# Two-block transformer forward pass with adaptive norms, gated recurrence and softmax attention

A Trainium2 kernel in raw Bass, and a series of changes to it. Each change is traced through the code, then its result is given.

The kernel records the work of each engine in a `Queue` and replays the five queues as parallel instruction streams. Every `do` adds one to its engine's own semaphore and returns a mark, the pair of semaphore and count; `wait` emits a wait only when that queue has not yet waited for as high a count. Weight chunks are loaded through four raw slots and most are split into high and low F32R parts in three slots, and `mm3` multiplies them with three matmuls per tile. `take` rotates the PSUM banks in a group of three and a group of five and makes PE wait for the bank's last readers. Most SBUF buffers are placed by `area` at fixed offsets and share bytes over time, so the marks, together with the order inside each queue, must order one use after another.

## The inputs

The reference program's inputs, by name, type and shape:

~~~text
x: float32 [1, 256, 1024]
c: float32 [1, 1024]
ctx: float32 [1, 256, 1024]
c_ctx: float32 [1024]
ada_w: float32 [1, 1024, 6144]
ada_b: float32 [1, 6144]
norm1_g: float32 [1, 1024]
w_in: float32 [1, 1024, 5120]
hg_lb: float32 [2, 512]
hg_onorm_g: float32 [1, 512]
w_a: float32 [1, 512, 1024]
w_b: float32 [1, 512, 1024]
w_out: float32 [1, 1024, 1024]
norm2_g: float32 [1, 1024]
ffn_up: float32 [1, 1024, 5632]
ffn_conv_w: float32 [1, 3, 3, 5632]
ffn_conv_b: float32 [1, 5632]
ffn_down: float32 [1, 2816, 1024]
final_g: float32 [1024]
norm1_g_2: float32 [1, 1024]
w_in_2: float32 [1, 1024, 2560]
q_norm_g_2: float32 [1, 64]
k_norm_g_2: float32 [1, 64]
rel_bias_2: float32 [1, 8, 257]
conv_w_2: float32 [1, 3, 256]
pool_w_2: float32 [1, 4, 64, 64]
pool_scale_2: float32 [1, 256]
w_out_2: float32 [1, 1024, 1024]
norm2_g_2: float32 [1, 1024]
w_mlp1_2: float32 [1, 1024, 4096]
w_mlp2_2: float32 [1, 4096, 1024]
~~~

## The kernel

This version passes the check below. Parts that the changes do not touch are left out, as marked.

~~~python
import numpy as np
import concourse.bass as bass
from concourse import mybir
F32 = mybir.dt.float32
F32R = mybir.dt.float32r
U8 = mybir.dt.uint8
ALU = mybir.AluOpType
ACT = mybir.ActivationFunctionType
AX = mybir.AxisListType
P = 128
T = 256
D = 1024
KT = D // P
NH = 4
CH = 2048
NRAW, NHI = 4, 3
EPS = 1e-6
LEVELS = [1, 2, 4, 8, 16, 32, 64]
HORDER = [0, 2, 4, 6, 1, 3, 5, 7]
VEC = {}
_at = 0
for _n, _w in [("norm1_g", 8), ("ada_b", 48), ("hg_lb", 8), ("onorm", 4), ("norm2_g", 8), ("conv_b", 44),
# ... lines 23 to 26 left out
NV = _at
CON = {}
# ... lines 29 to 32 left out
NC = _at
class Queue:
    def __init__(self, sem):
        self.sem, self.count, self.ops, self.seen = sem, 0, [], {}
    def wait(self, *marks):
        for sem, value in marks:
            if self.seen.get(sem.name, 0) < value:
                self.seen[sem.name] = value
                self.ops.append(lambda e, s=sem, v=value: e.wait_ge(s, v))
    def do(self, fn):
        self.count += 1
        self.ops.append(lambda e, f=fn: f(e).then_inc(self.sem, 1))
        return self.sem, self.count
    def go(self, fn):
        self.ops.append(fn)
    def replay(self, e):
        for op in self.ops:
            op(e)
def chunk_plan():
# ... lines 52 to 60 left out
    for n, item in enumerate(main):
        plan.append(item)
        if 9 <= n < 21 or 40 <= n < 44:
            plan.append(side.pop(0))
    return plan + side
def build(nc, io):
    sems = []
    def sem(name):
        s = nc.alloc_semaphore(name)
        sems.append(s)
        return s
    PE, SC, VE, PO, SY = (Queue(sem(n)) for n in ("pe_done", "act_done", "dve_done", "pool_done", "sp_done"))
    start = 16512
    cursor = [start]
    def place(name, shape, dt, offset):
        return nc.alloc_sbuf_tensor_at(name, shape, dt, offset=offset)
    def keep(name, shape, dt=F32):
        size = int(np.prod(shape[1:])) * (1 if dt == U8 else 4)
        t = place(name, shape, dt, cursor[0])
        cursor[0] += (size + 31) // 32 * 32
        return t
# ... lines 82 to 84 left out
    XR = keep("XR", [P, KT, T])
    con = keep("con", [P, NC])
    masks = keep("masks", [P, len(LEVELS), P], U8)
    vec = keep("vec", [P, NV])
    CB = keep("CB", [P, D])
    RS = keep("RS", [P, 512])
# ... lines 91 to 93 left out
    MOD = keep("MOD", [P, 16, 2])
    A1 = keep("A1", [P, KT, 2])
    MODX = keep("MODX", [P, 32])
    A2 = keep("A2", [P, KT])
    LBE = keep("LBE", [P, 8])
    LBM = keep("LBM", [P, 4])
    LB = keep("LB", [P, 4])
    LB1 = keep("LB1", [P, 4])
    MX = keep("MX", [P, 16])
    SM = keep("SM", [P, 16])
    base = cursor[0]
    def area(name, shape, kb, dt=F32):
        return place(name, shape, dt, base + int(kb * 1024))
    def v(name, i=0, n=None):
        a, w = VEC[name]
        return vec[:, a + i:a + i + (w if n is None else n)]
    def c(name):
        a, w = CON[name]
        return con[:, a:a + w]
    ident = c("ident")
    bank = [nc.alloc_psum_tensor(f"bank{i}", [P, 512], F32) for i in range(8)]
    freed = {i: [] for i in range(8)}
    turn = {"g": 0, "m": 0}
    def take(kind):
        b = turn[kind] % 3 if kind == "g" else 3 + turn[kind] % 5
        turn[kind] += 1
        PE.wait(*freed[b])
        freed[b] = []
        return b
    s_in = sem("inputs")
    n_in = [0]
    def load(eng, dst, src):
        n_in[0] += 16
        eng.go(lambda e: e.dma_start(dst, src).then_inc(s_in, 16))
    load(SC, vec[:, :], io["vec"])
    load(SC, con[:, :], io["con"])
    load(SC, masks[:, :, :], io["masks"])
    CX = area("CX", [P, KT, T], 32)
    load(SY, XR[:, :, :], io["xT"])
    load(SY, CX[:, :, :], io["ctxT"])
    load(SC, CB[:, :], io["c_row"].to_broadcast([P, D]))
    inputs = (s_in, n_in[0])
    plan = chunk_plan()
    s_raw = [sem(f"raw{i}") for i in range(NRAW)]
    n_raw = [0] * NRAW
    arrived, raw_free = {}, {}
    split_hi, split_lo = {}, {}
    hi_free = {}
    order = {}
    for n, (name, i, cols) in enumerate(plan):
        order[(name, i)] = n
    slot_of = {}
    nsplit = [0]
    issued = [0]
    prepped = [0]
    def issue_loads(upto):
        while issued[0] < min(upto, len(plan)):
            n = issued[0]
            name, i, cols = plan[n]
            s = n % NRAW
            if n >= NRAW:
                SY.wait(*raw_free[n - NRAW])
            SY.go(lambda e, s=s, name=name, i=i, cols=cols:
                  e.dma_start(raw[s][:, 0:cols], io[name][i]).then_inc(s_raw[s], 16))
            n_raw[s] += 16
            arrived[n] = (s_raw[s], n_raw[s])
            issued[0] += 1
    def lo_engine(name, i):
        if name == "w_in":
            return PO if i >= 2 else VE
        if name in ("ffn_up", "w_a", "w_b"):
            return PO
        return VE
    def prep(n):
# ... lines 168 to 189 left out
        L = lo_engine(name, i)
# ... lines 191 to 195 left out
    def prep_upto(n):
        while prepped[0] <= min(n, len(plan) - 1):
            prep(prepped[0])
            prepped[0] += 1
    side_done = {}
    def chunk(name, i):
        n = order[(name, i)]
        look = n + 2
        while look < len(plan) and plan[look][0] == "ada_hi":
            look += 1
        prep_upto(look)
        PE.wait(split_hi[n], split_lo[n])
        s = slot_of[n]
        return s, whi[s], wlo[s]
    def chunk_done(s, mark):
        hi_free[s] = [mark]
    def mm3(out, h, l, col, xh, xl, first, last, tell=False):
        PE.go(lambda e: e.matmul(out, h[:, col:col + P], xh, start=first, stop=False))
        PE.go(lambda e: e.matmul(out, h[:, col:col + P], xl, start=False, stop=False))
        op = lambda e: e.matmul(out, l[:, col:col + P], xh, start=False, stop=last)
        return PE.do(op) if last or tell else PE.go(op)
    m_ones = PO.do(lambda e: e.memset(ones[:, :], 1.0))
    m_eps = PO.do(lambda e: e.memset(eps[:, :], EPS))
    one128 = ones[:, 0:P]
    issue_loads(NRAW)
    HN = area("HN", [P, 2, KT, T], 72)
    H1h = area("H1h", [P, 2, KT, T], 0, F32R)
    H1l = area("H1l", [P, 2, KT, T], 16, F32R)
    SC.wait(inputs, m_eps)
    VE.wait(inputs)
    PE.wait(inputs, m_ones)
    sq = [SC.do(lambda e: e.activation(HN[:, 0, :, :], XR[:, :, :], ACT.Square)),
          VE.do(lambda e: e.tensor_tensor(HN[:, 1, :, :], CX[:, :, :], CX[:, :, :], ALU.mult))]
    PE.wait(*sq)
    b = take("m")
    for k in range(KT):
        op = lambda e, k=k, b=b: e.matmul(bank[b][:, :], one128, HN[:, :, k, :], start=k == 0, stop=k == KT - 1)
        m = PE.do(op) if k == KT - 1 else PE.go(op)
    sums = m
    def rstd(b, cols, n, out, after):
        SC.wait(after)
        m = SC.do(lambda e: e.activation(out[:, 0:cols], bank[b][:, 0:cols], ACT.Sqrt, bias=eps[:, 0:1],
                                         scale=1.0 / n))
        freed[b].append(m)
        VE.wait(m)
        return VE.do(lambda e: e.reciprocal(out[:, 0:cols], out[:, 0:cols]))
    c2 = SC.do(lambda e: e.activation(C2[:, :, :], v("c2").rearrange("p (k j) -> p k j", j=2), ACT.Silu))
    c_row_ready = SC.do(lambda e: e.activation(CB[:, :], CB[:, :], ACT.Silu))
    rs = rstd(b, 512, D, RS, sums)
    VE.wait(rs, sums)
    hn = [VE.do(lambda e: e.tensor_tensor(HN[:, 0, :, :], XR[:, :, :],
                                          RS[:, 0:T].unsqueeze(1).to_broadcast([P, KT, T]), ALU.mult)),
          VE.do(lambda e: e.tensor_tensor(HN[:, 1, :, :], CX[:, :, :],
                                          RS[:, T:2 * T].unsqueeze(1).to_broadcast([P, KT, T]), ALU.mult))]
    lbr = v("hg_lb").rearrange("p (r h) -> p r h", r=2)
    LBE2 = LBE[:, :].rearrange("p (r h) -> p r h", r=2)
    m = VE.do(lambda e: e.tensor_tensor(LBM[:, :], lbr[:, 0, :], lbr[:, 1, :], ALU.max))
    VE.wait(m)
    m = VE.do(lambda e: e.tensor_tensor(LBE2, lbr, LBM[:, :].unsqueeze(1).to_broadcast([P, 2, 4]), ALU.subtract))
    SC.wait(m)
    m = SC.do(lambda e: e.activation(LBE[:, :], LBE[:, :], ACT.Exp))
    VE.wait(m)
    m = VE.do(lambda e: e.tensor_tensor(LBM[:, :], LBE2[:, 0, :], LBE2[:, 1, :], ALU.add))
    VE.wait(m)
    m = VE.do(lambda e: e.reciprocal(LBM[:, :], LBM[:, :]))
    VE.wait(m)
    m = VE.do(lambda e: e.tensor_tensor(LB[:, :], LBE2[:, 0, :], LBM[:, :], ALU.mult))
    VE.wait(m)
    lb_ready = VE.do(lambda e: e.tensor_scalar(LB1[:, :], LB[:, :], -1.0, 1.0, ALU.mult, ALU.add))
    PE.wait(c2)
    bm = take("m")
    modp = bank[bm][:, 0:32].rearrange("p (f j) -> p f j", j=2)
    for i in range(8):
# ... lines 269 to 271 left out
        for f in range(2):
            for k in range(KT):
                op = lambda e, r=r, f=f, k=k, i=i: e.matmul(
                    modp[:, 2 * i + f, :], r[:, (f * KT + k) * P:(f * KT + k + 1) * P], C2[:, k, :],
                    start=k == 0, stop=k == KT - 1)
                m = PE.do(op) if f == 1 and k == KT - 1 else PE.go(op)
        raw_free[n] = [m]
        issue_loads(n + NRAW + 1)
# ... lines 280 to 286 left out
    m = VE.do(lambda e: e.scalar_tensor_tensor(
        A1[:, :, :], MOD[:, 8:16, :], 1.0, v("norm1_g").unsqueeze(2).to_broadcast([P, KT, 2]), ALU.add, ALU.mult))
    VE.wait(m, *hn)
    hs = []
    for k in range(KT):
# ... lines 292 to 304 left out
    F = area("F", [P, 2, 2, NH, T], 32)
    K = area("K", [P, 2, 2, NH, T], 48)
    VT = area("VT", [P, 2, NH, T], 64)
# ... lines 308 to 310 left out
    for i in range(6):
        s, h, l = chunk("w_in", i)
        for j in range(2):
            b = take("g")
            for k in range(KT):
                if i == 0 and j == 0:
                    PE.wait(his[k], h1[k])
                m = mm3(bank[b][:, :].rearrange("p (x t) -> p x t", x=2), h, l, (j * KT + k) * P,
                        H1h[:, :, k, :], H1l[:, :, k, :], k == 0, k == KT - 1)
            if j == 1:
                chunk_done(s, m)
            f = 2 * i + j
            d, head = f // 4, f % 4
            src = bank[b][:, :].rearrange("p (x t) -> p x t", x=2)
            SC.wait(m)
            if d == 2:
                a = SC.do(lambda e, src=src, head=head: e.activation(VT[:, :, head, :], src, ACT.Copy))
                vt_ready.append(a)
            else:
                SC.wait(*hn)
                a = SC.do(lambda e, src=src, d=d, head=head: e.activation(F[:, :, d, head, :], src, ACT.Sigmoid))
                VE.wait(a, lb_wait)
                f_ready[d].append(VE.do(lambda e, d=d, head=head: e.tensor_scalar(
                    F[:, :, d, head, :], F[:, :, d, head, :], LB1[:, head:head + 1], LB[:, head:head + 1],
                    ALU.mult, ALU.add)))
            freed[b].append(a)
    h1c_done = m
    XS = area("XS", [P, 2, NH, T], 72)
    xs1 = [PO]
    PO.wait(h1[-1], his[-1])
    m_xs = [PO.do(lambda e: e.memset(XS[:, 0, :, T - 1:T], 1.0)), PO.do(lambda e: e.memset(XS[:, 1, :, 0:1], 1.0))]
    kk = {}
    for x in (1, 0):
        for d in range(2):
            VE.wait(f_ready[d][-1])
# ... lines 346 to 359 left out
    Q = area("Q", [P, NH, T], 96)
    FU = area("FU", [P, NH, T], 76)
    SG = area("SG", [P, NH, T], 88)
    GA = area("GA", [P, 2 * NH, T], 8)
    GB = area("GB", [P, 2 * NH, T], 24)
    QF = area("QF", [P, 2, NH, T], 40)
    A = area("A", [P, 2, NH, T], 56)
    VX = area("VX", [P, 2, NH, P], 68)
    KS = area("KS", [P, NH, T], 72)
    KTT = area("KTT", [P, 2, 2, NH, P], 80)
    VC = area("VC", [P, 2, NH, P], 88)
    ST = area("ST", [P, 2, NH, P], 92)
# ... lines 372 to 376 left out
    ON = area("ON", [P, NH, T], 64)
# ... lines 378 to 380 left out
    MGl = area("MGl", [P, KT, T], 16, F32R)
    def pair(name, i, xh, xl, nk=KT, ready=()):
        s, h, l = chunk(name, i)
        b = take("g")
        PE.wait(*ready)
        for j in range(2):
            for k in range(nk):
                m = mm3(bank[b][:, j * T:(j + 1) * T], h, l, (j * nk + k) * P, xh[:, k, :], xl[:, k, :],
                        k == 0, k == nk - 1)
        chunk_done(s, m)
        return b, m
    def evict(b, m, out, func=ACT.Copy, after=()):
        SC.wait(m, *after)
        a = SC.do(lambda e: e.activation(out, bank[b][:, :], func))
        freed[b].append(a)
        return a
    def flat(ap):
        return ap.rearrange("p a b -> p (a b)")
    hx, hl = H1h[:, 0, :, :], H1l[:, 0, :, :]
    marks = {}
    def transposes(srcs, outs, after, before):
        PE.wait(*after)
        done = []
        for four, out in zip(srcs, outs):
            b = take("m")
            for n, src in enumerate(four):
                op = lambda e, b=b, n=n, src=src: e.transpose(bank[b][:, n * P:(n + 1) * P], src, ident)
                m = PE.do(op) if n == len(four) - 1 else PE.go(op)
            done.append(evict(b, m, out, after=before))
        return done
    def ctx_turn():
        srcs, outs = [], []
        for d in range(2):
            for t in range(2):
                srcs.append([K[:, 1, d, h, t * P:(t + 1) * P] for h in range(NH)])
                outs.append(flat(KTT[:, d, t, :, :]))
        for t in range(2):
            srcs.append([VT[:, 1, h, t * P:(t + 1) * P] for h in range(NH)])
            outs.append(flat(VC[:, t, :, :]))
        marks["turned"] = transposes(srcs, outs, kc + vt_ready, [his[-1], h1[-1]])
    def ctx_state():
        PE.wait(*marks["turned"])
        st = []
        for d in range(2):
            b = take("m")
            for h in range(NH):
                for t in range(2):
                    op = lambda e, b=b, d=d, h=h, t=t: e.matmul(
                        bank[b][:, h * P:(h + 1) * P], KTT[:, d, t, h, :], VC[:, t, h, :], start=t == 0, stop=t == 1)
                    m = PE.do(op) if (h, t) == (NH - 1, 1) else PE.go(op)
            st.append(evict(b, m, flat(ST[:, d, :, :])))
        marks["state"] = st
# ... lines 433 to 435 left out
    def x_start():
        VE.wait(*marks["q"], *kc)
        marks["qf"] = [VE.do(lambda e, d=d: e.tensor_tensor(QF[:, d, :, :], Q[:, :, :], F[:, 0, d, :, :], ALU.mult))
                       for d in range(2)]
        VE.wait(kk[0, 0], kk[0, 1])
        marks["ks"] = VE.do(lambda e: e.tensor_tensor(KS[:, :, :], K[:, 0, 0, :, :], K[:, 0, 1, :, :], ALU.add))
    def diagonal():
        PE.wait(marks["ks"], *marks["q"])
        marks["a"] = []
        for t in range(2):
            b = take("m")
            cols = slice(t * P, (t + 1) * P)
            for h in range(NH):
                op = lambda e, b=b, h=h, cols=cols: e.matmul(bank[b][:, h * P:(h + 1) * P], KS[:, h, cols],
                                                            Q[:, h, cols], start=True, stop=True)
                m = PE.do(op) if h == NH - 1 else PE.go(op)
            SC.wait(m, *marks["turned"])
            a = SC.do(lambda e, b=b, t=t: e.activation(A[:, t, :, t * P:(t + 1) * P],
# ... lines 454 to 457 left out
    def halves(ap, h):
        return ap.rearrange("p (b two h) -> p b two h", two=2, h=h)
    def level(li):
        h = LEVELS[li]
        PE.wait(*marks["qf"])
        PE.wait(*marks.get("kf", []))
        got = []
        for t in range(2):
            b = take("m")
            cols = slice(t * P, (t + 1) * P)
            for hd in range(NH):
                o = halves(bank[b][:, hd * P:(hd + 1) * P], h)
                qr = halves(QF[:, 0, hd, cols], h)
                ql = halves(QF[:, 1, hd, cols], h)
                PE.go(lambda e, o=o, qr=qr, hd=hd, cols=cols: e.matmul(o[:, :, 1, :], K[:, 0, 0, hd, cols],
                                                                      qr[:, :, 1, :], start=True, stop=True))
                op = lambda e, o=o, ql=ql, hd=hd, cols=cols: e.matmul(o[:, :, 0, :], K[:, 0, 1, hd, cols],
                                                                     ql[:, :, 0, :], start=True, stop=True)
                m = PE.do(op) if hd == NH - 1 else PE.go(op)
            got.append((b, m))
        for t, (b, m) in enumerate(got):
            VE.wait(m, *marks["a"])
            a = VE.do(lambda e, b=b, t=t: e.copy_predicated(
                A[:, t, :, t * P:(t + 1) * P],
                masks[:, li, :].unsqueeze(1).to_broadcast([P, NH, P]),
                bank[b][:, :].rearrange("p (h t) -> p h t", h=NH)))
            freed[b].append(a)
            marks["ap"] = a
        grow(h, got[-1][1])
    def blocks(d, h):
        f = F[:, 0, d, :, :].rearrange("p a t -> p (a t)")
        return f.rearrange("p (b two h) -> p b two h", two=2, h=h)[:, :, :, 0]
    def grow(h, read):
        nb = NH * T // (2 * h)
        VE.wait(read)
        q0, q1 = (halves(QF[:, d, :, :].rearrange("p a t -> p (a t)"), h) for d in range(2))
        k0, k1 = (halves(K[:, 0, d, :, :].rearrange("p a t -> p (a t)"), h) for d in range(2))
        f0, f1 = blocks(0, h), blocks(1, h)
        def times(x, f):
            return VE.do(lambda e: e.tensor_tensor(x, x, f.unsqueeze(2).to_broadcast([P, nb, h]), ALU.mult))
# ... lines 498 to 504 left out
    def level_wide():
        PE.wait(*marks["qf"], *marks["kf"])
        marks["aw"] = []
        for d in range(2):
            b = take("m")
            ks, ts = (slice(0, P), slice(P, T)) if d == 0 else (slice(P, T), slice(0, P))
            for h in range(NH):
                op = lambda e, b=b, d=d, h=h, ks=ks, ts=ts: e.matmul(
                    bank[b][:, h * P:(h + 1) * P], K[:, 0, d, h, ks], QF[:, d, h, ts], start=True, stop=True)
                m = PE.do(op) if h == NH - 1 else PE.go(op)
            SC.wait(m, *marks["turned"])
            a = SC.do(lambda e, b=b, d=d, ts=ts: e.activation(
# ... lines 517 to 521 left out
    def outputs():
        PE.wait(marks["ap"], *marks["aw"], *marks["a"], *marks["qf"], *marks["state"], *marks["vx"])
        marks["o"] = []
        for hp in range(2):
            b = take("m")
            for j in range(2):
                h = 2 * hp + j
                o = bank[b][:, j * T:(j + 1) * T]
                for t in range(2):
                    PE.go(lambda e, o=o, h=h, t=t: e.matmul(o, VX[:, t, h, :], A[:, t, h, :], start=t == 0,
                                                            stop=False))
                PE.go(lambda e, o=o, h=h: e.matmul(o, ST[:, 0, h, :], QF[:, 0, h, :], start=False, stop=False))
                op = lambda e, o=o, h=h: e.matmul(o, ST[:, 1, h, :], QF[:, 1, h, :], start=False, stop=True)
                m = PE.do(op) if j == 1 else PE.go(op)
            marks["o"].append((b, m))
    def readout_squares():
        for hp, (b, m) in enumerate(marks["o"]):
            a = evict(b, m, flat(ON[:, 2 * hp:2 * hp + 2, :]), after=marks["vx"])
            SC.wait(a, *marks["t1_free"])
            a = SC.do(lambda e, hp=hp: e.activation(SQo[:, 2 * hp:2 * hp + 2, :], ON[:, 2 * hp:2 * hp + 2, :],
                                                    ACT.Square))
            marks["sqo", hp] = a
# ... lines 544 to 565 left out
    def fourier_1():
        PE.wait(*marks["fu"])
        marks["t1"] = []
        for t in range(2):
            for gp in range(2):
                b = take("m")
                for j in range(2):
                    op = lambda e, b=b, t=t, g=2 * gp + j, j=j: e.matmul(
                        bank[b][:, j * T:(j + 1) * T], FU[:, g, t * P:(t + 1) * P], c("dft_c"), start=True, stop=True)
                    m = PE.do(op) if j == 1 else PE.go(op)
                marks["t1"].append(evict(b, m, flat(T1[:, t, 2 * gp:2 * gp + 2, :]),
                                         after=[marks["state_pe"]]))
# ... lines 578 to 634 left out
    hx_done = m
    def quad(name, i, xh, xl):
        s, h, l = chunk(name, i)
        out = []
        for jp in range(2):
            b = take("g")
            for j in range(2):
                for k in range(NH):
                    m = mm3(bank[b][:, j * T:(j + 1) * T], h, l, ((2 * jp + j) * NH + k) * P, xh[:, k, :], xl[:, k, :],
                            k == 0, k == NH - 1)
            out.append((b, m))
        chunk_done(s, m)
        return out
    def gated(b, m, g, ready, f):
        VE.wait(m, ready)
        a = VE.do(lambda e: e.tensor_tensor(flat(g[:, f:f + 2, :]), bank[b][:, :], flat(g[:, f:f + 2, :]), ALU.mult))
        freed[b].append(a)
        return a
# ... lines 653 to 674 left out
    def mods(a, n):
        prep_upto(max(order[("ada_hi", i)] for i in range(a // 2, (a + n) // 2)))
        VE.wait(side_done[(a + n) // 2 - 1])
        mod_ready[a] = VE.do(lambda e: e.tensor_tensor(MODX[:, a:a + n], MODX[:, a:a + n], v("ada_b", 16 + a, n),
                                                       ALU.add))
# ... lines 680 to 682 left out
    def add_to_x(b, m, f, gate, sq):
        VE.wait(m)
        for j in range(2):
            g = 1.0 if gate is None else MODX[:, gate + f + j:gate + f + j + 1]
            a = VE.do(lambda e, j=j, g=g: e.scalar_tensor_tensor(
                XR[:, f + j, :], bank[b][:, j * T:(j + 1) * T], g, XR[:, f + j, :], ALU.mult, ALU.add))
        freed[b].append(a)
        if sq is None:
            return a
        return squares(sq, f, a)
    def squares(sq, f, after):
        SC.wait(after)
        return SC.do(lambda e: e.activation(sq[:, f:f + 2, :], XR[:, f:f + 2, :], ACT.Square))
    def sum_squares(sq, ready):
        b = take("m")
        for f in range(KT):
            if f % 2 == 0:
                PE.wait(ready[f])
            op = lambda e, f=f: e.matmul(bank[b][:, 0:T], one128, sq[:, f, :], start=f == 0, stop=f == KT - 1)
            m = PE.do(op) if f == KT - 1 else PE.go(op)
        return rstd(b, T, D, RS, m)
    def normed(rs, gain, shift, tmp, xh, xl):
        out = []
        VE.wait(rs)
        ts, hs = [], []
        for k in range(KT):
            ts.append(VE.do(lambda e, k=k: e.scalar_tensor_tensor(tmp[:, k, :], XR[:, k, :], gain[:, k:k + 1],
                                                                  RS[:, 0:T], ALU.mult, ALU.mult)))
            SC.wait(ts[k])
            if shift is None:
                hs.append(SC.do(lambda e, k=k: e.activation(xh[:, k, :], tmp[:, k, :], ACT.Copy)))
            else:
                hs.append(SC.do(lambda e, k=k: e.activation(xh[:, k, :], tmp[:, k, :], ACT.Identity,
                                                            bias=shift[:, k:k + 1])))
        for k in range(KT):
            VE.wait(hs[k])
            if shift is None:
                op = lambda e, k=k: e.tensor_tensor(xl[:, k, :], tmp[:, k, :], xh[:, k, :].bitcast(F32), ALU.subtract)
            else:
                op = lambda e, k=k: e.scalar_tensor_tensor(xl[:, k, :], tmp[:, k, :], shift[:, k:k + 1],
                                                           xh[:, k, :].bitcast(F32), ALU.add, ALU.subtract)
            out.append([hs[k], VE.do(op)])
        return out
    def pair_when(name, i, xh, xl, ready):
        s, h, l = chunk(name, i)
        b = take("g")
        for j in range(2):
            for k in range(KT):
                if j == 0:
                    PE.wait(*ready[k])
                m = mm3(bank[b][:, j * T:(j + 1) * T], h, l, (j * KT + k) * P, xh[:, k, :], xl[:, k, :],
                        k == 0, k == KT - 1)
        chunk_done(s, m)
        return b, m
# ... lines 737 to 748 left out
    AH = area("AH", [P, 22, T], 0, F32R)
    AL = area("AL", [P, 22, T], 72, F32R)
    Y = [area(f"Y{i}", [P, 2, T], 56 + 2 * i) for i in range(2)]
    SI = [area(f"SI{i}", [P, T], 60 + i) for i in range(2)]
    AT = [area(f"AT{i}", [P, T], 62 + i) for i in range(2)]
# ... lines 754 to 783 left out
        y_free[i % 2] = [at_m]
        SC.wait(at_m, merge_done)
        ah = SC.do(lambda e, i=i, at=at: e.activation(AH[:, i, :], at[:, :], ACT.Copy))
        VE.wait(ah)
        al = VE.do(lambda e, i=i, at=at: e.tensor_tensor(AL[:, i, :], at[:, :], AH[:, i, :].bitcast(F32),
                                                         ALU.subtract))
        a_ready.append([ah, al])
    def deep(name, f, xh, xl, nk, ready, b, half, first):
        for part in range(2):
            s, h, l = chunk(name, 2 * f + part)
            for kk_ in range(nk):
                k = part * nk + kk_
                if first:
                    PE.wait(*ready[k])
                m = mm3(bank[b][:, half * T:(half + 1) * T], h, l, kk_ * P, xh[:, k, :], xl[:, k, :],
                        k == 0, k == 2 * nk - 1, kk_ == nk - 1)
            chunk_done(s, m)
        return m
    mods(24, 8)
    VE.wait(mod_ready[24])
    sq = {}
    SQ2 = area("SQ2", [P, KT, T], 48)
    for fp in range(4):
        b = take("g")
        for half in range(2):
            m = deep("ffn_down", 2 * fp + half, AH, AL, 11, a_ready, b, half, fp == 0 and half == 0)
        sq[2 * fp] = add_to_x(b, m, 2 * fp, 24, SQ2)
    down_done = m
    rs = sum_squares(SQ2, sq)
    VE.wait(rs)
    sq2 = {}
    for f in range(KT):
        x = VE.do(lambda e, f=f: e.scalar_tensor_tensor(XR[:, f, :], XR[:, f, :], v("final_g", f, 1), RS[:, 0:T],
                                                        ALU.mult, ALU.mult))
        if f % 2 == 1:
            SC.wait((PE.sem, PE.count))
            sq2[f - 1] = squares(SQ2, f - 1, x)
    BI = area("BI", [P, 8, 384], 56)
    s_bias = sem("bias")
    SY_bias = [a_ready[-1][0], a_ready[-1][1]]
    SC.wait(*SY_bias)
    SC.go(lambda e: e.dma_start(BI[:, :, :], io["bias"]).then_inc(s_bias, 16))
    bias_ready = (s_bias, 16)
    H3h = area("H3h", [P, KT, T], 24, F32R)
    H3l = area("H3l", [P, KT, T], 32, F32R)
    TMP2 = area("TMP2", [P, KT, T], 40)
    rs = sum_squares(SQ2, sq2)
    h3 = normed(rs, v("norm1_g_2"), None, TMP2, H3h, H3l)
    PP = area("PP", [P, 20, T], 0)
    SCR = area("SCR", [P, 8 * 384], 68)
    S0 = SCR[:, 0:8 * P].rearrange("p (h s) -> p h s", h=8)
    S1 = SCR[:, 8 * P:8 * 384].rearrange("p (h s) -> p h s", h=8)
    PT = area("PT", [P, 3, 8, P], 80)
    VV = area("VV", [P, 2, NH, P], 92)
# ... lines 838 to 840 left out
    Z = area("Z", [P, 2, T], 24)
    YC = area("YC", [P, 2, T], 26)
# ... lines 843 to 846 left out
    PM = area("PM", [P, 2, T], 34)
    UP = area("UP", [P, 2, T], 36)
    pp = {}
    qk = {}
    for i in range(10):
# ... lines 852 to 872 left out
        if i == 6:
# ... lines 874 to 876 left out
            for t in range(2):
                per = 4 if t == 0 else 2
                ns = P * (t + 1)
                for g0 in range(0, 8, per):
                    b = take("m")
                    for n in range(per):
                        h = HORDER[g0 + n]
                        lo_p, tile = 64 * (h % 2), h // 2
                        op = lambda e, b=b, n=n, ns=ns, lo_p=lo_p, tile=tile, t=t: e.matmul(
                            bank[b][:, n * ns:(n + 1) * ns], PP[lo_p:lo_p + 64, tile, t * P:(t + 1) * P],
                            PP[lo_p:lo_p + 64, 4 + tile, 0:ns], start=True, stop=True)
                        m = PE.do(op) if n == per - 1 else PE.go(op)
                    VE.wait(m, down_done)
                    dst = (S0 if t == 0 else S1)[:, g0:g0 + per, :]
# ... lines 891 to 896 left out
                    s_marks.append(a)
            VE.wait(*s_marks)
            mx = [VE.do(lambda e: e.tensor_reduce(MX[:, 0:8], S0, AX.X, ALU.max, negate=True)),
                  VE.do(lambda e: e.tensor_reduce(MX[:, 8:16], S1, AX.X, ALU.max, negate=True))]
            SC.wait(*mx)
            for n in range(16):
                sv = S0[:, n, :] if n < 8 else S1[:, n - 8, :]
                ex = SC.do(lambda e, n=n, sv=sv: e.activation(sv, sv, ACT.Exp, bias=MX[:, n:n + 1],
                                                              accum_out=SM[:, n:n + 1]))
            VE.wait(ex)
            rc = VE.do(lambda e: e.reciprocal(SM[:, :], SM[:, :]))
            VE.wait(rc)
            pn = [VE.do(lambda e: e.tensor_tensor(S0, S0, SM[:, 0:8].unsqueeze(2).to_broadcast([P, 8, P]), ALU.mult)),
                  VE.do(lambda e: e.tensor_tensor(S1, S1, SM[:, 8:16].unsqueeze(2).to_broadcast([P, 8, T]),
                                                  ALU.mult))]
    in2_done = (PE.sem, PE.count)
    VE.wait(pp[6], pp[7], pp[8], in2_done)
    z = VE.do(lambda e: e.tensor_tensor(Z[:, :, :], PP[:, 14:16, :], PP[:, 16:18, :], ALU.mult))
    VE.wait(z)
    cw2 = v("conv_w_2").rearrange("p (f w) -> p f w", w=3)
    for f in range(2):
        y = VE.do(lambda e, f=f: e.tensor_scalar(YC[:, f, :], Z[:, f, :], cw2[:, f, 2:3], None, ALU.mult))
    for s in (1, 2):
        VE.wait(y)
        for f in range(2):
            y = VE.do(lambda e, f=f, s=s: e.scalar_tensor_tensor(YC[:, f, s:T], Z[:, f, 0:T - s],
                                                                 cw2[:, f, 2 - s:3 - s], YC[:, f, s:T],
                                                                 ALU.mult, ALU.add))
    VE.wait(y)
    y = VE.do(lambda e: e.tensor_tensor(YC[:, :, :], YC[:, :, :], PP[:, 12:14, :], ALU.mult))
    mix = {}
    h3_done = [h3[-1][0], h3[-1][1]]
    def to_mix(src, k, n, after):
        SC.wait(after, *h3_done)
        a = SC.do(lambda e: e.activation(MXh[:, k:k + n, :], src, ACT.Copy))
        VE.wait(a)
        return [a, VE.do(lambda e: e.tensor_tensor(MXl[:, k:k + n, :], src, MXh[:, k:k + n, :].bitcast(F32),
                                                   ALU.subtract))]
    mix[4] = mix[5] = to_mix(YC[:, :, :], 4, 2, y)
    U = PP[:, 18:20, :]
    VE.wait(pp[9])
    def shifted(dst, src, w):
        a = VE.do(lambda e: e.tensor_copy(dst[..., 0:w], src[..., 0:w]))
        return [a, VE.do(lambda e: e.tensor_tensor(dst[..., w:T], src[..., w:T], src[..., 0:T - w], ALU.add))]
# ... lines 941 to 946 left out
    for n, (f, src, w) in enumerate(groups):
        lo_p = 64 * (n % 2)
        y = VE.do(lambda e, f=f, src=src, w=w, lo_p=lo_p: e.tensor_scalar(PM[lo_p:lo_p + 64, f, :], src, 1.0 / w, None,
                                                                         ALU.mult))
    VE.wait(y)
# ... lines 952 to 954 left out
    PW = place("PW", [P, 2, P], F32, base + 96 * 1024)
    s_pw = sem("pool_w")
    SC.wait(down_done)
    SC.go(lambda e: e.dma_start(PW[:, :, :], io["pool_w"]).then_inc(s_pw, 16))
    PE.wait(y, (s_pw, 16))
    b = take("m")
# ... lines 961 to 964 left out
    for f in range(2):
        y = VE.do(lambda e, b=b, f=f: e.tensor_scalar(UP[:, f, :], bank[b][:, f * T:(f + 1) * T],
                                                      v("pool_scale", f, 1), None, ALU.mult))
    freed[b].append(y)
    mix[6] = mix[7] = to_mix(UP[:, :, :], 6, 2, y)
# ... lines 970 to 976 left out
    for tp in range(2):
        b = take("m")
        for j in range(2):
            for par in range(2):
# ... lines 981 to 983 left out
                w = [VV[:, t, h // 2, 64 * par:64 * par + 64] for t in range(2)]
                PE.go(lambda e, o=o, w=w, n=n: e.matmul(o[:, 0:P], w[0], PT[:, 0, n, :], start=True, stop=True))
                PE.go(lambda e, o=o, w=w, n=n: e.matmul(o[:, P:T], w[0], PT[:, 1, n, :], start=True, stop=False))
                m = PE.do(lambda e, o=o, w=w, n=n: e.matmul(o[:, P:T], w[1], PT[:, 2, n, :], start=False, stop=True))
        src = bank[b][:, :].rearrange("p (a t) -> p a t", a=2)
        mix[2 * tp] = mix[2 * tp + 1] = to_mix(src, 2 * tp, 2, m)
# ... lines 990 to 996 left out
    for i in range(4):
        b, m = pair_when("w_out_2", i, MXh, MXl, ready)
        sq[2 * i] = add_to_x(b, m, 2 * i, None, SQ3)
    out2_done = m
    rs = sum_squares(SQ3, sq)
    PP_free = out2_done
    h4 = normed(rs, v("norm2_g_2"), None, TMP3, H4h, H4l)
    FH = area("FH", [P, 32, T], 24, F32R)
    FL = area("FL", [P, 32, T], 56, F32R)
    FF = [area(f"FF{i}", [P, 2, T], 88 + 2 * i) for i in range(2)]
    FQ = [area(f"FQ{i}", [P, 2, T], 92 + 2 * i) for i in range(2)]
    f_ready2 = []
    ff_free = [[], []]
    for i in range(16):
# ... lines 1011 to 1023 left out
        f_ready2 += [[a, l], [a, l]]
    s_out = sem("stores")
    for fp in range(4):
        b = take("g")
        for half in range(2):
            m = deep("w_mlp2", 2 * fp + half, FH, FL, 16, f_ready2, b, half, fp == 0 and half == 0)
        x = add_to_x(b, m, 2 * fp, None, None)
        SY.wait(x)
        SY.go(lambda e, fp=fp: e.dma_start(io["out"][:, 2 * fp:2 * fp + 2, :], XR[:, 2 * fp:2 * fp + 2, :])
              .then_inc(s_out, 16))
    SY.wait((s_out, 64))
    with nc.Block() as block:
# ... lines 1036 to 1039 left out
        block.tensor(PE.replay)
def tiles(w, ft, kt, order=None):
    k, n = w.shape
    b = w.reshape(k // P, P, n // P, P).transpose(2, 1, 0, 3)
    if order is not None:
        b = b[order]
    if ft:
        b = b.reshape(-1, ft, P, k // P, P).transpose(0, 2, 1, 3, 4)
        return np.ascontiguousarray(b.reshape(b.shape[0], P, -1))
    b = b.reshape(-1, P, 2, k // P // 2, P).transpose(0, 2, 1, 3, 4)
    return np.ascontiguousarray(b.reshape(-1, P, k // P // 2 * P))
def columns(a):
    a = np.asarray(a)
    return a.reshape(-1, P).T
def constants():
    con = np.zeros((P, NC), np.float32)
    def put(name, x):
        a, w = CON[name]
        con[:, a:a + w] = x.reshape(P, w)
    put("ident", np.eye(P))
    i = np.arange(P)
    ang = 2 * np.pi * (np.outer(i, i) % P) / P
    put("dft_c", np.concatenate([np.cos(ang), np.sin(ang)], 1))
    j = np.arange(T)
    ang = 2 * np.pi * (np.outer(j, j) % T) / T
    s = 1.0 / np.sqrt(T * P)
    both = np.stack([np.cos(ang) * s, -np.sin(ang) * s])
    put("dft_l", both.reshape(2, 2, P, T).transpose(2, 1, 0, 3))
    put("blk", (i[:, None] // 64 == i[None, :] // 64).astype(np.float32))
    r = np.zeros((P, 2, 16))
    for f in range(2):
        for p in range(P):
            w = 2 ** (2 * f + p // 64 + 1)
            r[p, f] = w / np.minimum(np.arange(16) + 1, w)
    put("poolr", r)
    masks = np.zeros((P, len(LEVELS), P), np.uint8)
    for n, h in enumerate(LEVELS):
        masks[:, n] = (i[:, None] // (2 * h) == i[None, :] // (2 * h)) & (i[:, None] // h != i[None, :] // h)
    return con, masks
def bias_rows(rel):
    t, s = np.arange(T)[:, None], np.arange(T)[None, :]
    full = rel[:, np.clip(t - s, -128, 128) + 128]
    full = np.where((s // 64 <= t // 64)[None], full, np.float32(-1e30)).astype(rel.dtype)
    full = full[HORDER]
    a = full[:, 0:P, 0:P].transpose(1, 0, 2).reshape(P, -1)
    b = full[:, P:T, :].transpose(1, 0, 2).reshape(P, -1)
    return np.ascontiguousarray(np.concatenate([a, b], 1).reshape(P, 8, 384))
def kernel(**inputs):
    import concourse.bacc as bacc
    from concourse.bass_utils import run_bass_kernel_spmd as run
    g = {k: np.asarray(x) for k, x in inputs.items()}
    con, masks = constants()
    dup = lambda a: np.concatenate([a.reshape(-1), a.reshape(-1)])[:, None]
    cols = {
        "norm1_g": columns(g["norm1_g"]), "ada_b": columns(g["ada_b"]), "hg_lb": columns(g["hg_lb"]),
# ... lines 1095 to 1101 left out
    }
    pw = np.zeros((P, 2, P), np.float32)
    for n in range(4):
        a = 64 * (n % 2)
# ... lines 1106 to 1108 left out
    arrays = {
        "vec": np.ascontiguousarray(np.concatenate([cols[n] for n in VEC], 1)),
        "con": con, "masks": masks,
        "xT": np.ascontiguousarray(g["x"][0].T.reshape(KT, P, T).transpose(1, 0, 2)),
        "ctxT": np.ascontiguousarray(g["ctx"][0].T.reshape(KT, P, T).transpose(1, 0, 2)),
# ... lines 1114 to 1123 left out
    }
    nc = bacc.Bacc("TRN2", target_bir_lowering=False, num_devices=1)
    io, feed = {}, {}
    for name, a in arrays.items():
        feed[f"in_{name}"] = a
        io[name] = nc.dram_tensor(f"in_{name}", a.shape, mybir.dt.from_np(a.dtype), kind="ExternalInput").ap()
    io["out"] = nc.dram_tensor("out_x", (P, KT, T), F32, kind="ExternalOutput").ap()
    build(nc, io)
    r = run(nc, [feed], core_ids=[0])
    got = r.results[0]["out_x"]
    return np.ascontiguousarray(got.transpose(2, 1, 0).reshape(1, T, D))
~~~

## The check

Each version is built for the chip and then run in the instruction-level simulator with its race detector on. The run must end, and the outputs must be finite and agree with the reference within bounds. A version can fail by a data race (a PSUM bank conflict among them), a semaphore race, a deadlock, NaN or inf, wrong values, a read of memory that it has not written, or a refusal by the build. The simulator fills memory that was never written with NaN and refuses most reads of bytes that still belong to an earlier tile.

## Change 1, to the kernel above

This one passes the check and is taken as given; a later change starts from it.

~~~diff
--- before.py
+++ after.py
@@ -909,7 +909,7 @@
             pn = [VE.do(lambda e: e.tensor_tensor(S0, S0, SM[:, 0:8].unsqueeze(2).to_broadcast([P, 8, P]), ALU.mult)),
                   VE.do(lambda e: e.tensor_tensor(S1, S1, SM[:, 8:16].unsqueeze(2).to_broadcast([P, 8, T]),
                                                   ALU.mult))]
-    in2_done = (PE.sem, PE.count)
+    in2_done = m if False else (PE.sem, PE.count)
     VE.wait(pp[6], pp[7], pp[8], in2_done)
     z = VE.do(lambda e: e.tensor_tensor(Z[:, :, :], PP[:, 14:16, :], PP[:, 16:18, :], ALU.mult))
     VE.wait(z)
~~~

## Change 2, to the kernel above

~~~diff
--- before.py
+++ after.py
@@ -127,8 +127,9 @@
         eng.go(lambda e: e.dma_start(dst, src).then_inc(s_in, 16))
     load(SC, vec[:, :], io["vec"])
     load(SC, con[:, :], io["con"])
-    load(SC, masks[:, :, :], io["masks"])
     CX = area("CX", [P, KT, T], 32)
+    MASKF = area("MASKF", [P, len(LEVELS), P], 40)
+    load(SC, MASKF[:, :, :], io["masks"])
     load(SY, XR[:, :, :], io["xT"])
     load(SY, CX[:, :, :], io["ctxT"])
     load(SC, CB[:, :], io["c_row"].to_broadcast([P, D]))
@@ -247,6 +248,7 @@
                                           RS[:, 0:T].unsqueeze(1).to_broadcast([P, KT, T]), ALU.mult)),
           VE.do(lambda e: e.tensor_tensor(HN[:, 1, :, :], CX[:, :, :],
                                           RS[:, T:2 * T].unsqueeze(1).to_broadcast([P, KT, T]), ALU.mult))]
+    m_masks = VE.do(lambda e: e.tensor_copy(masks[:, :, :], MASKF[:, :, :]))
     lbr = v("hg_lb").rearrange("p (r h) -> p r h", r=2)
     LBE2 = LBE[:, :].rearrange("p (r h) -> p r h", r=2)
     m = VE.do(lambda e: e.tensor_tensor(LBM[:, :], lbr[:, 0, :], lbr[:, 1, :], ALU.max))
@@ -327,7 +329,7 @@
                 a = SC.do(lambda e, src=src, head=head: e.activation(VT[:, :, head, :], src, ACT.Copy))
                 vt_ready.append(a)
             else:
-                SC.wait(*hn)
+                SC.wait(*hn, m_masks)
                 a = SC.do(lambda e, src=src, d=d, head=head: e.activation(F[:, :, d, head, :], src, ACT.Sigmoid))
                 VE.wait(a, lb_wait)
                 f_ready[d].append(VE.do(lambda e, d=d, head=head: e.tensor_scalar(
@@ -476,7 +478,7 @@
                 m = PE.do(op) if hd == NH - 1 else PE.go(op)
             got.append((b, m))
         for t, (b, m) in enumerate(got):
-            VE.wait(m, *marks["a"])
+            VE.wait(m, m_masks, *marks["a"])
             a = VE.do(lambda e, b=b, t=t: e.copy_predicated(
                 A[:, t, :, t * P:(t + 1) * P],
                 masks[:, li, :].unsqueeze(1).to_broadcast([P, NH, P]),
@@ -1072,7 +1074,7 @@
             w = 2 ** (2 * f + p // 64 + 1)
             r[p, f] = w / np.minimum(np.arange(16) + 1, w)
     put("poolr", r)
-    masks = np.zeros((P, len(LEVELS), P), np.uint8)
+    masks = np.zeros((P, len(LEVELS), P), np.float32)
     for n, h in enumerate(LEVELS):
         masks[:, n] = (i[:, None] // (2 * h) == i[None, :] // (2 * h)) & (i[:, None] // h != i[None, :] // h)
     return con, masks
~~~

The masks arrive as float32 in a new buffer `MASKF` at offset 40, and a VE `tensor_copy` converts them into `masks`, with `m_masks` awaited in two places. Two things are to be checked: whether every write into the bytes of `MASKF`, those of `F` included, is ordered after the `tensor_copy` has read them, and whether `copy_predicated` reads `masks` only after `m_masks`.

`MASKF` holds 7 × 128 float32 values, 3584 bytes per partition, from 40 to 43.5 KiB; `CX` ends at 40 KiB. `F` spans 32 to 48 KiB, 8 KiB per `x` and 4 KiB per `d`, so the shared bytes lie in `F[:, 1, 0, :, :]`. The Sigmoid on ACT writes them first, behind `SC.wait(*hn, m_masks)`. The `dve_done` marks are 3 and 4 for `hn` and 5 for `m_masks`, and ACT has waited for 7 before its Exp. The copy has read `MASKF` before any Sigmoid writes; the in-place `tensor_scalar` follows the Sigmoid.

`VE.wait(inputs)` demands all six loads, a count of 96, before the copy. The load is float32 on both sides; the Trainium skill ("DMA: Bandwidth & Descriptors") leaves casting DMAs to GpSimd alone, and this one does not cast, so ACT can issue it. The values 0 and 1 convert exactly to uint8.

`copy_predicated` runs on VE, whose `VE.wait(m)` after the `LBM` maximum already required count 6. It reads `masks` only after `m_masks`.

Verdict: it passes the check.

Result: the version passed the check.

## Change 3, on top of change 2

~~~diff
--- before.py
+++ after.py
@@ -329,7 +329,7 @@
                 a = SC.do(lambda e, src=src, head=head: e.activation(VT[:, :, head, :], src, ACT.Copy))
                 vt_ready.append(a)
             else:
-                SC.wait(*hn, m_masks)
+                SC.wait(*hn)
                 a = SC.do(lambda e, src=src, d=d, head=head: e.activation(F[:, :, d, head, :], src, ACT.Sigmoid))
                 VE.wait(a, lb_wait)
                 f_ready[d].append(VE.do(lambda e, d=d, head=head: e.tensor_scalar(
~~~

The ACT queue no longer names `m_masks` in its wait before the Sigmoid writes into `F`; only `hn` stays there. Two things are to be checked: whether an earlier wait in the `SC` queue already reaches a `dve_done` count at or past `m_masks`, and whether every write to the bytes that `F` shares with `MASKF` comes after that wait.

The `VE.do` calls count 1 for the square of `CX`, 2 for the reciprocal in `rstd`, 3 and 4 for `hn`, 5 for `m_masks`, 6 for the maximum into `LBM` and 7 for the subtraction into `LBE2`. ACT then has `SC.wait(m)` on mark 7 in front of its Exp. VE itself stops at `VE.wait(m)` for that Exp, so no eighth increment can stand in for one of the seven. When ACT passes, mark 5 has been reached. `Queue.wait` skips any value not above the one in `seen`, so with 7 recorded neither `hn` nor `m_masks` would emit a wait here.

`MASKF` occupies 40 to 43.5 KiB, inside `F[:, 1, 0, :, :]` at 40 to 44 KiB. Its first writers are the Sigmoids with `d` = 0, in trips `i` = 0 and 1 of the `w_in` loop. They stand after the Exp in the same ACT stream, and the in-place `tensor_scalar` waits for `a`. Every one of these writes therefore follows the copy's read.

Verdict: it passes the check.

Result: the version passed the check.

## Change 4, on top of change 2

~~~diff
--- before.py
+++ after.py
@@ -478,7 +478,7 @@
                 m = PE.do(op) if hd == NH - 1 else PE.go(op)
             got.append((b, m))
         for t, (b, m) in enumerate(got):
-            VE.wait(m, m_masks, *marks["a"])
+            VE.wait(m, *marks["a"])
             a = VE.do(lambda e, b=b, t=t: e.copy_predicated(
                 A[:, t, :, t * P:(t + 1) * P],
                 masks[:, li, :].unsqueeze(1).to_broadcast([P, NH, P]),
~~~

The wait before `copy_predicated` in `level` no longer names `m_masks`. Two things are to be checked: whether the `VE` queue has, before the first `copy_predicated`, already waited for a `dve_done` count at or past `m_masks`, and whether `MASKF` stays intact until the `tensor_copy` into `masks` has read it.

`m_masks` is the fifth `VE.do`: the square, the reciprocal and the two of `hn` come before it. The sixth is the maximum into `LBM`, and `VE.wait(m)` directly after it holds the VE stream until `dve_done` reaches 6. Only VE increments that semaphore, and nothing behind the wait has been issued, so count 6 needs all six instructions finished. `level` is called later in the same stream. The first `copy_predicated` therefore reads `masks` after the copy has completed, and `Queue.wait` would have emitted nothing for 5 with 6 already in `seen`.

`VE.wait(inputs)` at 96 puts all six loads, the one into `MASKF` included, before the `tensor_copy`. The bytes at 40 to 43.5 KiB belong next to `F[:, 1, 0, :, :]`, which ACT writes behind `SC.wait(*hn, m_masks)`, so the source is intact while it is read. The destination `masks` comes from `keep`, whose cursor only advances, and every `area` starts at `base` beyond it. The predicate holds the converted values at every level.

Verdict: it passes the check.

Result: the version passed the check.

## Change 5, on top of change 1

~~~diff
--- before.py
+++ after.py
@@ -209,11 +209,11 @@
         return s, whi[s], wlo[s]
     def chunk_done(s, mark):
         hi_free[s] = [mark]
-    def mm3(out, h, l, col, xh, xl, first, last, tell=False):
+    def mm3(out, h, l, col, xh, xl, first, last):
         PE.go(lambda e: e.matmul(out, h[:, col:col + P], xh, start=first, stop=False))
         PE.go(lambda e: e.matmul(out, h[:, col:col + P], xl, start=False, stop=False))
         op = lambda e: e.matmul(out, l[:, col:col + P], xh, start=False, stop=last)
-        return PE.do(op) if last or tell else PE.go(op)
+        return PE.do(op) if last else PE.go(op)
     m_ones = PO.do(lambda e: e.memset(ones[:, :], 1.0))
     m_eps = PO.do(lambda e: e.memset(eps[:, :], EPS))
     one128 = ones[:, 0:P]
@@ -796,7 +796,9 @@
                 if first:
                     PE.wait(*ready[k])
                 m = mm3(bank[b][:, half * T:(half + 1) * T], h, l, kk_ * P, xh[:, k, :], xl[:, k, :],
-                        k == 0, k == 2 * nk - 1, kk_ == nk - 1)
+                        k == 0, k == 2 * nk - 1)
+                if kk_ == nk - 1 and m is None:
+                    m = PE.do(lambda e: e.nop())
             chunk_done(s, m)
         return m
     mods(24, 8)
~~~

`mm3` loses its `tell` parameter, and `deep` instead issues a PE `nop` that increments `pe_done` where a part ends without a `last` matmul. Two things are to be checked: whether the mark given to `chunk_done` is reached only after the part's matmuls have finished reading `whi[s]` and `wlo[s]`, and whether `m` is `None` at exactly the part ends that need a mark.

For `ffn_down`, `nk` is 11, so part 0 issues 33 matmuls on `whi[s]` and `wlo[s]`, none with an increment. Then comes `PE.do(lambda e: e.nop())`, and its mark goes to `chunk_done`. The Trainium skill ("PSUM — Partial Sum Buffer") states that a nop runs on the sequencer, which waits only for earlier instructions to be dispatched. The mark can be reached while those matmuls still read the slot.

`PE.go` returns nothing, so `m` is `None` at `k` = 10, the end of part 0. Part 1 ends at `k` = 21 with `last` true and a mark. The nops stand where intended.

The early increment also breaks older marks, which are plain counts of `pe_done`. Before the first nop, PE has waited for `ready[0]` to `ready[10]` and, in `take("g")`, for the readers of one bank of three. ACT can still be waiting for count c of an earlier matmul. At c − 1 the nop supplies the missing increment, and ACT passes with that matmul in flight. This semaphore race exists before anything waits on the nop's own mark.

Verdict: it fails with a semaphore race.

Result: the version failed with a semaphore race.

~~~text
SemaphoreRace: PE (I-6214) increments semaphore 100:pe_done from 156 to 157 and is not ordered after Activation (I-977)'s wait for it >= 154, which can be met by PE (I-6102) (incremented it to 153), PE (I-6126) (incremented it to 154) and also by PE (I-6102) (incremented it to 153) and this update: on hardware the wait may pass after either.
~~~

## Change 6, on top of change 2

~~~diff
--- before.py
+++ after.py
@@ -798,7 +798,9 @@
                 if first:
                     PE.wait(*ready[k])
                 m = mm3(bank[b][:, half * T:(half + 1) * T], h, l, kk_ * P, xh[:, k, :], xl[:, k, :],
-                        k == 0, k == 2 * nk - 1, kk_ == nk - 1)
+                        k == 0, k == 2 * nk - 1)
+                if kk_ == nk - 1 and m is None:
+                    m = PE.do(lambda e: e.nop())
             chunk_done(s, m)
         return m
     mods(24, 8)
~~~

`deep` stops passing `tell` to `mm3` and, where a part's final `mm3` returns no mark, increments `pe_done` from a PE `nop`. Two things are to be checked: whether `deep` takes the `nop` path only at part ends whose matmul carries no increment, and whether that increment implies that the matmuls before it have finished reading the slot that `chunk_done` releases.

`mm3` is now called with `tell` at its default `False`, so it returns a mark only when `last` is true, and `PE.go` otherwise returns nothing. For `ffn_down` with `nk` = 11, part 0 ends at `k` = 10 with `m` as `None`, and part 1 ends at `k` = 21 with a real mark. The nop path is taken at the end of part 0 only, once per `deep` call.

That nop follows 33 matmuls without an increment. By the Trainium skill ("PSUM — Partial Sum Buffer"), a nop's increment fires once earlier instructions are dispatched and does not signal their completion. The slot given to `chunk_done` can be released while matmuls still read it.

An older mark fails sooner. At the first nop PE has acknowledged only the first 20 of the 22 `a_ready` entries, and `take("g")` has covered one of three banks. ACT can be waiting on `pe_done` for count c, carried by an earlier matmul. With c − 1 reached, either that matmul or the nop makes c, so ACT can pass with the matmul unfinished. The semaphore race arises at the nop's increment, ahead of any use of the released slot.

Verdict: it fails with a semaphore race.

Result: the version failed with a semaphore race.

~~~text
SemaphoreRace: PE (I-6216) increments semaphore 100:pe_done from 156 to 157 and is not ordered after Activation (I-978)'s wait for it >= 154, which can be met by PE (I-6104) (incremented it to 153), PE (I-6128) (incremented it to 154) and also by PE (I-6104) (incremented it to 153) and this update: on hardware the wait may pass after either.
~~~
